# A change to a kernel

A Trainium2 kernel in raw Bass. Each change is traced through the code before it is run; then its result is given, and at the end why.

## The inputs

From the reference program:

~~~python
D_MODEL = 1024
BATCH = 1
SEQ = 256
DEPTH = 2
GRID_W = 64
CTX_LEN = 256
DIFF_HEADS = D_MODEL // 256
DIFF_QK_DIM = 64
DIFF_V_DIM = 2 * DIFF_QK_DIM
DIFF_WIDTH = DIFF_HEADS * DIFF_V_DIM
GLA_HEADS = D_MODEL // 256
GLA_DK = 64
GLA_DV = 128
GLA_WIDTH = GLA_HEADS * GLA_DV
GLA_GATE_RANK = 16
GLA_GATE_NORMALIZER = 16.0
GLA_CHUNK = 64
MIX_WIDTH = DIFF_WIDTH + GLA_WIDTH
Q_BLOCK = 128
ROPE_THETA = 10000.0
D_FF = 2816
N_EXPERTS = 8
TOP_K = 2
N_DENSE = (DEPTH + 1) // 2
N_MOE = DEPTH // 2
N_MOD = 6
EPS = 1e-6
IN_SIZES = (2 * DIFF_HEADS * DIFF_QK_DIM, 2 * DIFF_HEADS * DIFF_QK_DIM, DIFF_WIDTH, GLA_HEADS * GLA_DK, GLA_HEADS * GLA_DK, GLA_WIDTH, GLA_WIDTH, 2 * GLA_GATE_RANK)
IN_OFFSETS = tuple(int(o) for o in np.cumsum(IN_SIZES)[:-1])
N_IN = int(sum(IN_SIZES))
kernel_name = 'hybrid_diffattn_gla_moe_dit_block'
_drawn_inputs = setup_inputs
def setup_inputs(seed: int = 0) -> dict:
    key = jax.random.key(seed)
    ks = jax.random.split(key, 24)
    f32 = jnp.float32
    nrm = lambda k, shape, s: jax.random.normal(k, shape, f32) * s
    gain = lambda k, shape: 1.0 + 0.02 * jax.random.normal(k, shape, f32)
    return {
        'x': nrm(ks[0], (BATCH, SEQ, D_MODEL), 1.0),
        'c': nrm(ks[1], (BATCH, D_MODEL), 1.0),
        'ctx': nrm(ks[2], (BATCH, CTX_LEN, D_MODEL), 1.0),
        'c_ctx': nrm(ks[3], (D_MODEL,), 1.0),
        'w_mod': nrm(ks[4], (DEPTH, D_MODEL, N_MOD * D_MODEL), 0.5 * D_MODEL ** -0.5),
        'b_mod': nrm(ks[5], (DEPTH, N_MOD * D_MODEL), 0.02),
        'g_pre_mix': gain(ks[6], (DEPTH, D_MODEL)),
        'g_post_mix': gain(ks[7], (DEPTH, D_MODEL)),
        'g_pre_ffn': gain(ks[8], (DEPTH, D_MODEL)),
        'g_post_ffn': gain(ks[9], (DEPTH, D_MODEL)),
        'w_in': nrm(ks[10], (DEPTH, D_MODEL, N_IN), D_MODEL ** -0.5),
        'gla_gate_w2': nrm(ks[11], (DEPTH, 2, GLA_GATE_RANK, GLA_HEADS * GLA_DK), GLA_GATE_RANK ** -0.5),
        'gla_gate_b': nrm(ks[12], (DEPTH, 2, GLA_HEADS * GLA_DK), 0.1),
        'diff_lambda': nrm(ks[13], (DEPTH, 4, DIFF_QK_DIM), 0.1),
        'diff_subln': gain(ks[14], (DEPTH, DIFF_V_DIM)),
        'gla_onorm': gain(ks[15], (DEPTH, GLA_DV)),
        'w_out': nrm(ks[16], (DEPTH, MIX_WIDTH, D_MODEL), MIX_WIDTH ** -0.5),
        'ffn_w1': nrm(ks[17], (N_DENSE, D_MODEL, D_FF), D_MODEL ** -0.5),
        'ffn_w3': nrm(ks[18], (N_DENSE, D_MODEL, D_FF), D_MODEL ** -0.5),
        'ffn_w2': nrm(ks[19], (N_DENSE, D_FF, D_MODEL), D_FF ** -0.5),
        'router': nrm(ks[20], (N_MOE, D_MODEL, N_EXPERTS), D_MODEL ** -0.5),
        'moe_w1': nrm(ks[21], (N_MOE, N_EXPERTS, D_MODEL, D_FF), D_MODEL ** -0.5),
        'moe_w3': nrm(ks[22], (N_MOE, N_EXPERTS, D_MODEL, D_FF), D_MODEL ** -0.5),
        'moe_w2': nrm(ks[23], (N_MOE, N_EXPERTS, D_FF, D_MODEL), D_FF ** -0.5),
    }
def setup_inputs(seed=0):
    import zlib
    import numpy as np
    out = dict(_drawn_inputs(seed))
    spreads = {}
    factors = {'g_pre_mix': 3.208,
     'g_post_mix': 4.336,
     'g_post_ffn': 5.976,
     'diff_lambda': 2.978,
     'diff_subln': 4.358,
     'gla_onorm': 3.93}
    for name, (base, spread) in spreads.items():
        noise = np.random.default_rng([zlib.crc32(name.encode()), seed]).standard_normal(out[name].shape)
        drawn = base * np.exp(spread * noise) if base else spread * noise
        out[name] = __import__('jax').numpy.asarray(drawn.astype(out[name].dtype))
    for name, factor in factors.items():
        out[name] = (out[name] * factor).astype(out[name].dtype)
    return out
~~~

## The kernel

This version passes the check below. Parts that the changes do not touch are left out, as marked.

~~~python
import itertools
from contextlib import ExitStack
import concourse.bass as bass
from concourse import mybir
F32 = mybir.dt.float32
F32R = mybir.dt.float32r
I32 = mybir.dt.int32
ACT = mybir.ActivationFunctionType
ALU = mybir.AluOpType
X_AXIS = mybir.AxisListType.X
P = 128
D_MODEL, CTX, LAT, DEPTH = 1024, 256, 256, 2
T = CTX + LAT
TILES = T // P
KT = D_MODEL // P
HEADS, QK, VD = 4, 64, 128
WIDTH = HEADS * VD
RANK = 16
CHUNK = 64
# ... lines 20 to 41 left out
    at, n = {}, 0
    for stage in STAGES:
        at[stage] = n
# ... lines 45 to 48 left out
    at, n = {}, 0
# ... lines 50 to 82 left out
LAST_OF, MID_OF = (CHUNK - 1, 0), (CHUNK // 2 - 1, CHUNK // 2)
def chunk_order(d):
    n = CTX // CHUNK
# ... lines 86 to 138 left out
        for dp in range(4):
# ... lines 140 to 164 left out
A_ACTT = 22528
A_GATE = 30720
A_V, A_GV, A_GG, A_GQ, A_GK = 34816, 36864, 38912, 40960, 41984
# ... lines 168 to 172 left out
A_AM = A_GW2
# ... lines 174 to 177 left out
    at = {}
# ... lines 179 to 194 left out
HALVES = (slice(0, UNIT // 2), slice(UNIT // 2, UNIT))
# ... lines 196 to 198 left out
def build(nc, ctx, units, x_in, ctx_in, const_in, cols_in, wsm_in, gw2_in, lam_in, rope_in, out):
    def at(name, offset, shape, dt=F32):
# ... lines 201 to 215 left out
    gexp = at("gexp", A_ACTT, [P, 4, 4, T])
# ... lines 217 to 223 left out
    gv = at("gv", A_GV, [P, TILES, WIDTH])
# ... lines 225 to 251 left out
    Am = at("Am", A_AM, [P, 2, 2, P])
# ... lines 253 to 270 left out
    rank, one = at("rank", A_GL + 3000, [P, EXPERTS]), at("one", A_GL + 3008, [P, EXPERTS])
# ... lines 272 to 295 left out
    psum = nc.alloc_psum_tensor("psum", [P, BANKS, 512], F32)
# ... lines 297 to 311 left out
    def bank(key):
        return psum[:, JOBS[key] % BANKS, :]
# ... lines 314 to 404 left out
    def _(pool):
# ... lines 406 to 410 left out
        pool.memset(Am[:, :, :, :], 0.0).then_inc(sem("zeros"), 1)
# ... lines 412 to 439 left out
    def _(act):
# ... lines 441 to 451 left out
        def copy_out(key, dst, src, scale=1.0):
# ... lines 453 to 480 left out
        def mean_square(name, l, stage, tiles, src, junk, wait, some=None):
# ... lines 482 to 523 left out
        def gate_exps(l, dp):
            done = sem(f"gexp{l}")
            act.wait_ge(sem(f"gsub{l}"), 2 * dp + 2)
            lo = CTX if l == 1 else 0
            act.activation(gexp[:, 1, dp, lo:T], gexp[:, 0, dp, lo:T], ACT.Exp, scale=-1.0).then_inc(done, 1)
            act.activation(gexp[:, 2, dp, :], gexp[:, 2, dp, :], ACT.Exp).then_inc(done, 1)
            act.wait_ge(done, 4 + 3 * dp + 1)
            act.activation(gexp[:, 0, dp, lo:T], gexp[:, 0, dp, lo:T], ACT.Exp).then_inc(done, 1)
        def in_projection(l):
# ... lines 533 to 542 left out
            for u in range(IN_K):
                split_upto(U["in", l] + IN_F + u + 2)
                for g in token_pairs(l, u):
                    dst = (v, gv, gg)[u // 2][:, 2 * g:2 * g + 2, (u % 2) * 256:(u % 2 + 1) * 256]
# ... lines 547 to 554 left out
            for dp in range(4):
                wait_copied(act, ("G", l, dp))
                act.activation(gexp[:, 3, dp, :], GT[:, dp, :], ACT.Exp).then_inc(sem(f"gexp{l}"), 1)
        def attention(l):
            items = attn_items(l)
            n = len(items)
            for i in range(n + 2):
# ... lines 562 to 574 left out
                if i == 1:
                    act.wait_ge(sem(f"gsub{l}"), 8)
                    act.wait_ge(sem(f"gexp{l}"), 4)
# ... lines 578 to 760 left out
    def _(dve):
# ... lines 762 to 767 left out
        def split_upto(n):
            while split[0] <= min(n, U["moe", 1] - 1):
# ... lines 770 to 773 left out
                for half, part in enumerate(HALVES):
                    dve.wait_ge(hi_ready, 2 * SPLIT_AT[i] + half + 1)
# ... lines 776 to 830 left out
        def in_projection(l):
# ... lines 832 to 850 left out
            for dp in range(4):
# ... lines 852 to 854 left out
                lo = CTX // CHUNK if l == 1 else 0
                at_chunk = lambda i, lo: g[:, lo:, i:i + 1].to_broadcast([P, T // CHUNK - lo, CHUNK])
                dve.tensor_tensor(by_chunk(gexp[:, 0, dp, :])[:, lo:], g[:, lo:], at_chunk(MID_OF[d], lo),
                                  ALU.subtract).then_inc(sem(f"gsub{l}"), 1)
                dve.tensor_tensor(by_chunk(gexp[:, 2, dp, :]), at_chunk(LAST_OF[d], 0), g, ALU.subtract).then_inc(sem(f"gsub{l}"), 1)
        by_chunk = lambda a: a.rearrange("p (c n) -> p c n", n=CHUNK)
        def gate_products(l, dp):
            d, pair = divmod(dp, 2)
            dve.wait_ge(sem(f"gexp{l}"), 4 + 3 * (dp + 1))
            link(dve.tensor_copy(decay[:, dp, :], by_chunk(gexp[:, 3, dp, :])[:, :, LAST_OF[d]]))
            for kind, other in ((2, gkT), (0, gqT), (1, gkT), (3, gqT)):
                lo = CTX if l == 1 and kind != 2 else 0
                dve.tensor_tensor(gexp[:, kind, dp, lo:T], gexp[:, kind, dp, lo:T], other[:, pair, lo:T],
# ... lines 868 to 915 left out
        def gla(l):
# ... lines 917 to 934 left out
            for i, (h, t) in enumerate(gla_items(l)):
# ... lines 936 to 945 left out
                empties(dve.copy_predicated(Am[:, i % 2, :, :].rearrange("p d n -> p (d n)"), tri.bitcast(I32),
# ... lines 947 to 1002 left out
        for q in range(4):
            key = ("H2", q)
            part = slice((q % 2) * 512, (q % 2 + 1) * 512)
# ... lines 1006 to 1011 left out
        two = lambda i: rt[:, 2 * i:2 * i + 2]
# ... lines 1013 to 1015 left out
        key = ("LG",)
# ... lines 1017 to 1036 left out
        key = ("POS",)
# ... lines 1038 to 1054 left out
        def output(p):
            for h in range(2):
                dve.wait_ge(esem("ey_hi"), 2 * p + h + 1)
                part = slice(h * 512, (h + 1) * 512)
                dve.tensor_tensor(ey_lo[:, part], psum[:, down_bank(p, h), :], ey_hi[:, part].bitcast(F32),
                                  ALU.subtract).then_inc(esem("ey_lo"), 1)
        def added(p, n, bank_of):
            tt, part = n // 2, slice((n % 2) * 512, (n % 2 + 1) * 512)
# ... lines 1063 to 1137 left out
    def _(pe):
# ... lines 1139 to 1145 left out
        def mod_step(kind, l, j):
            key = (kind, l, j)
            if kind == "mod":
# ... lines 1149 to 1151 left out
                for k in range(KT):
                    group = slice(32 * (k % 4), 32 * (k % 4 + 1))
# ... lines 1154 to 1234 left out
                if u == G_AFTER:
                    gate_sums(l)
        def rotate(l):
            for b in range(4):
                key = ("rope", l, b)
                src = qT if b < 2 else kT
                wait_emptied(pe, key)
                for i in range(2):
                    h = 2 * (b % 2) + i
                    wait_copied(pe, ("F", l, h + (0 if b < 2 else 4)))
                    ins = pe.matmul(bank(key)[:, i * 256:(i + 1) * 256], const[:, C_PERM:C_PERM + P], src[:, h, CTX:T],
                                    start=True, stop=True)
                ins.then_inc(filled, 1)
        def attention(l):
            items = attn_items(l)
            n = len(items)
            pe.wait_ge(sem(f"roped{l}"), 4)
            for g in range(2):
                for u in range(2):
                    wait_copied(pe, ("K", l, u, g))
            for i in range(n + 2):
                if i < n:
                    h, t = items[i]
                    keys = n_keys(t)
                    for j in range(2):
                        key = ("S", l, i, j)
                        wait_emptied(pe, key)
                        r = slice(j * QK, (j + 1) * QK)
                        pe.matmul(bank(key)[:, 0:keys], qT[r, h, t * P:(t + 1) * P], kT[r, h, 0:keys], start=True,
                                  stop=True).then_inc(filled, 1)
                beside_item(l, "att", 2 * i)
                if 1 <= i <= n:
                    key, keys = ("PT", l, i - 1), n_keys(items[i - 1][1])
                    pe.wait_ge(sem(f"probs{l}"), i)
                    wait_emptied(pe, key)
                    for k in range(keys // P):
                        ins = pe.transpose(bank(key)[:, k * P:(k + 1) * P], probs[:, (i - 1) % 2, 0, k * P:(k + 1) * P], ident)
                    ins.then_inc(filled, 1)
                if i >= 2:
                    key, (h, t) = ("O", l, i - 2), items[i - 2]
                    wait_copied(pe, ("PT", l, i - 2))
                    wait_emptied(pe, key)
                    tiles = n_keys(t) // P
                    for k in range(tiles):
                        ins = pe.matmul(bank(key)[:, 0:P], probsT[:, i % 2, k * P:(k + 1) * P], v[:, k, h * P:(h + 1) * P],
                                        start=k == 0, stop=k == tiles - 1)
                    ins.then_inc(filled, 1)
                beside_item(l, "att", 2 * i + 1)
        def gla(l):
            for u in range(2, 4):
                for g in range(2):
                    wait_copied(pe, ("K", l, u, g))
            for dp in range(4):
                pair = dp % 2
                key = ("KT", l, dp)
                pe.wait_ge(sem(f"gmul{l}"), 4 * dp + 1)
                wait_emptied(pe, key)
                for t in range(TILES):
                    ins = pe.transpose(bank(key)[:, t * P:(t + 1) * P], gexp[:, 2, dp, t * P:(t + 1) * P], ident)
                ins.then_inc(filled, 1)
            for dp in range(4):
                pair = dp % 2
                wait_copied(pe, ("KT", l, dp))
                for half in range(2):
                    key = ("DS", l, dp, half)
                    wait_emptied(pe, key)
                    r = slice(half * CHUNK, (half + 1) * CHUNK)
                    for t in range(TILES):
                        for hh in range(2):
                            ins = pe.matmul(bank(key)[hh * QK:(hh + 1) * QK, t * P:(t + 1) * P],
                                            klT[r, dp, t, hh * QK:(hh + 1) * QK],
                                            gv[r, t, (2 * pair + hh) * P:(2 * pair + hh + 1) * P], start=True, stop=True)
                    ins.then_inc(filled, 1)
            pe.wait_ge(sem(f"gmul{l}"), 16)
            items = gla_items(l)
            for i in range(len(items) + 1):
                if i < len(items):
                    h, t = items[i]
                    pair, r = h // 2, slice((h % 2) * QK, (h % 2 + 1) * QK)
                    key = ("M", l, i)
# ... lines 1315 to 1322 stand in the diff
                    h, t = items[i - 1]
                    pair, r = h // 2, slice((h % 2) * QK, (h % 2 + 1) * QK)
                    key = ("OG", l, i - 1)
                    wait_copied(pe, ("M", l, i - 1))
                    if i == 1:
                        for dp in range(4):
                            for half in range(2):
# ... lines 1330 to 1337 stand in the diff
                        c = 2 * t + half
                        ins = pe.matmul(bank(key)[half * CHUNK:(half + 1) * CHUNK, 0:P],
                                        gexp[r, 3, 2 * d + pair, c * CHUNK:(c + 1) * CHUNK], states[r, 2 * d + pair, c, :],
                                        start=False, stop=n == len(parts) - 1, skip_group_check=True)
                    ins.then_inc(filled, 1)
        def out_projection(l):
            tiles = token_tiles(l, "out")
            pe.wait_ge(sem(f"merged{l}"), 2)
            for f in range(KT):
                key = ("MT", l, f)
                src = od if f < 4 else og
                wait_emptied(pe, key)
                for t in tiles:
                    ins = pe.transpose(bank(key)[:, t * P:(t + 1) * P], src[:, t, (f % 4) * P:(f % 4 + 1) * P], ident)
                ins.then_inc(filled, 1)
            for u in range(OUT_UNITS):
                s = unit(U["out", l] + u)
                for g in range(2 if l == 0 else 1):
                    key = ("Y", l, u, g)
                    wait_emptied(pe, key)
                    for i in range(2):
                        t = (2 * g if l == 0 else 2) + i
                        for k in range(KT):
                            pe.wait_ge(sem(f"act_lo_out{l}"), k + 1)
                            ins = three(bank(key)[:, i * 256:(i + 1) * 256], lambda a: acts[a][:, k, t * P:(t + 1) * P],
                                        lambda b: weights[b][:, s, k * 256:(k + 1) * 256], k == 0, k == KT - 1)
                    ins.then_inc(filled, 1)
        def dense_ffn():
            for j in range(UP_UNITS):
                s = unit(U["up", 0] + j)
                for i in range(2):
                    key = ("GU", 0, j, i)
                    wait_emptied(pe, key)
                    for k in range(KT):
                        if j == 0 and i == 0:
                            pe.wait_ge(sem("act_lo_ffn0"), k + 1)
                        ins = three(bank(key), lambda a: weights[a][:, s, k * 256 + i * P:k * 256 + (i + 1) * P],
                                    lambda b: acts[b][:, k, :], k == 0, k == KT - 1)
                    ins.then_inc(filled, 1)
            for t in range(TILES):
                for h in range(2):
                    wait_emptied(pe, ("D", 0, t, h))
            for f in range(FT):
                s = unit(U["down", 0] + f // 2)
                pe.wait_ge(sem("ffn_lo"), f + 1)
                for t in range(TILES):
                    for h in range(2):
                        c0 = (f % 2) * D_MODEL + h * 512
                        ins = three(bank(("D", 0, t, h)), lambda a: (ffn_hi, ffn_lo)[a][:, f % 2, t * P:(t + 1) * P],
                                    lambda b: weights[b][:, s, c0:c0 + 512], f == 0, f == FT - 1)
                        if f == FT - 1:
                            ins.then_inc(filled, 1)
                if f < FT - 1:
                    ins.then_inc(sem("down_tiles"), 1)
        pe.wait_ge(sem("c_ready"), 2)
        for l in range(DEPTH):
            if l == 0:
                for n, here in enumerate(mod_steps([(0, j) for j in range(MOD_A)])):
                    if n == 1:
                        pe.wait_ge(const_loaded, 16)
                    for key in here:
                        mod_step(*key)
            turn(l, "mix")
            in_projection(l)
            attention(l)
            gla(l)
            gates_on_all(l, 0)
            out_projection(l)
            gates_on_all(l, 1)
            turn(l, "ffn")
            if l == 0:
                dense_ffn()
        for q in range(4):
            key, tt = ("H2", q), q // 2
            wait_emptied(pe, key)
            for k in range(4):
                kk = 4 * (q % 2) + k
                wait_copied(pe, ("T", 1, "ffn", kk))
                ins = pe.transpose(bank(key)[:, k * P:(k + 1) * P], h2T[:, kk, tt * P:(tt + 1) * P], ident)
            ins.then_inc(filled, 1)
        key = ("LG",)
# ... lines 1419 to 1424 left out
        key = ("POS",)
# ... lines 1426 to 1526 left out
def constants():
# ... lines 1528 to 1531 left out
    same = (i[:, None] // CHUNK) == (i[None, :] // CHUNK)
# ... lines 1533 to 1553 left out
def pack(inputs):
# ... lines 1555 to 1565 left out
    for stage, l in STAGES:
# ... lines 1567 to 1581 left out
        else:
            for e in reversed(range(EXPERTS)):
                for c in range(FC):
                    both = np.concatenate([a[w][0, e][:, c * 256:(c + 1) * 256] for w in ("moe_w1", "moe_w3")], 1)
                    both = both.reshape(2, 4, P, 512)
                    for half in range(2):
                        put(both[half].transpose(1, 0, 2).reshape(P, UNIT))
# ... lines 1589 to 1625 left out
~~~

## The check

Each version is built for the chip and then run in the instruction-level simulator with its race detector on. The run must end, and the outputs must be finite and agree with the reference within bounds. A version can fail by a data race, a semaphore race, a deadlock, NaN or inf, wrong values, a read of memory that it has not written, or a refusal by the build. The simulator fills memory that was never written with NaN and refuses most reads of bytes that still belong to an earlier tile.

## Change 1, to the kernel above

~~~diff
--- before.py
+++ after.py
@@ -1315,8 +1315,11 @@
                     wait_emptied(pe, key)
                     for d in range(2):
                         dp = 2 * d + pair
-                        ins = pe.matmul(bank(key)[:, d * P:(d + 1) * P], gexp[r, 1, dp, t * P:(t + 1) * P],
-                                        gexp[r, 0, dp, t * P:(t + 1) * P], start=True, stop=True)
+                        for half in range(2):
+                            a = half * CHUNK
+                            c = slice(t * P + a, t * P + a + CHUNK)
+                            ins = pe.matmul(bank(key)[a:a + CHUNK, d * P + a:d * P + a + CHUNK], gexp[r, 1, dp, c],
+                                            gexp[r, 0, dp, c], start=True, stop=True)
                     ins.then_inc(filled, 1)
                 beside_item(l, "gla", 2 * i)
                 if i >= 1:
@@ -1330,8 +1333,10 @@
                                 wait_copied(pe, ("DS", l, dp, half))
                     wait_emptied(pe, key)
                     for d in range(2):
-                        pe.matmul(bank(key)[:, 0:P], Am[:, (i - 1) % 2, d, :], gv[:, t, h * P:(h + 1) * P],
-                                  start=d == 0, stop=False, skip_group_check=True)
+                        for half in range(2):
+                            rows = slice(half * CHUNK, (half + 1) * CHUNK)
+                            pe.matmul(bank(key)[rows, 0:P], Am[:, (i - 1) % 2, d, rows], gv[:, t, h * P:(h + 1) * P],
+                                      start=d == 0, stop=False, skip_group_check=True)
                     parts = [(half, d) for half in range(2) for d in range(2)
                              if 2 * t + half != chunk_order(d)[0]]
                     for n, (half, d) in enumerate(parts):
~~~

### Trace

1. Hunks in order.
- Hunk 1, job ("M", l, i): one matmul per direction with a [128,128] output becomes two with [64,64] outputs. Bank of that job, partitions a:a+64, columns d*128+a to d*128+a+64. Operands are the slices `gexp[r, 1, dp, c]` and `gexp[r, 0, dp, c]`. `filled` is still raised once.
- Hunk 2, job ("OG", l, i-1): one matmul per direction from `Am` becomes two, each giving 64 output rows from 64 columns of `Am`. The flags are still `start=d == 0, stop=False`. No semaphore is altered.

2. Shapes in hunk 1. For i=0, with h=0 and t=0, r=0:64. At d=0, half=0: a=0, c=0:64, output rows 0:64, columns 0:64. At half=1: a=64, c=64:128, output rows 64:128, columns 64:128. At d=1 the columns are 128:192 and 192:256. A middle trip with h=1, t=2 has r=64:128 and c=256:320, then 320:384. The last possible tile, t=3, ends at c=448:512, and T is 512. lhsT is [64,64], rhs is [64,64] and the output is [64,64], so every shape agrees. Row i of the old output was lhsT column i (a key token) and column j was a query token. The new blocks land where the old diagonal blocks stood, with the same contraction.

3. Are these placements legal? The row start is 0 or 64, from `r`. The output start is 0 or 64. The Trainium skill (TensorE: Matmul & The Clock Gate) allows tile positions taken from operand start partitions at 0/32/64/96. The DS job already pairs `klT[r, ...]` with output rows `hh * QK`, so 64 by 64 tiles at all four positions are built. Both operands of each new matmul start on the same partition, since both use `r`. This closes.

4. Does a later start=True in the M bank destroy an earlier block? The order is (d0,h0), (d0,h1), (d1,h0), (d1,h1), all with start=True. The third clears written bits in quadrants 0 and 1 of the bank, where block (d0,h0) already sits. The Trainium skill (PSUM — Partial Sum Buffer) says bits are cleared, not data, and nothing accumulates afterwards in this job. All four blocks survive.

5. Can the two column tiles or row tiles collide? Within one M job h is fixed, so `r` is fixed and there is one row tile. The two halves are different column tiles on disjoint partitions, which the PSUM page permits in one bank at once. The next job uses its own bank under `wait_emptied`. No conflict arises.

6. What about the half of the M bank that is no longer written? Rows 0:64, columns 64:128, for example, keep old data. The reader is `dve.copy_predicated(Am[:, i % 2, :, :].rearrange("p d n -> p (d n)"), tri.bitcast(I32),` whose source line is left out; its destination spans 256 columns, so the source must cover the off-diagonal blocks. Two questions follow: are those bytes initialised, and are they selected?

7. Initialised? The DS jobs of the same layer precede M: four dp by two halves gives eight jobs. Each writes rows `hh * QK` for hh=0,1 and columns for t=0..3, that is all 128 partitions and 512 columns. The bank is `JOBS[key] % BANKS`; the job numbering is left out, but eight DS jobs in sequence cover eight banks. KT, PT and in-projection jobs also write wide areas earlier. With this order, the leftover bytes are written values rather than NaN. They belong to the single tensor `psum`, allocated once, so no earlier tile's ownership is involved. Reading bytes whose bits are clear is not peculiar to M: the KT and DS jobs issue repeated start writes in a bank and are read afterwards.

8. Is that leftover read ordered? DVE waits for the M job to be filled, and matmuls complete in program order by the Trainium skill (TensorE page). So the DS write in that bank is complete before the M increment. The next writer waits for the bank to be emptied, through `empties(...)` on the same copy. The increment sits on the last matmul, `ins` of d=1, half=1. No race is seen.

9. Selected? The masks `tri` are built in `constants()`, where `same = (i[:, None] // CHUNK) == (i[None, :] // CHUNK)` is printed; the line that combines it is left out. The algebra fixes the matter independently. `gexp` kinds 0 and 1 are measured from each chunk's own middle (`at_chunk(MID_OF[d], lo)`), so a cross-chunk product has mismatched references and would be wrong if used. Cross-chunk terms come from `states`. A correct version must therefore mask off-diagonal blocks. They stay at the zeros of `pool.memset(Am[:, :, :, :], 0.0)`, and a predicated copy leaves them alone, so stale PSUM values never enter.

10. Hunk 2 by hand. For item 0, slot 0, d=0, half=0: lhsT is `Am[:, 0, 0, 0:64]`, [128,64]; rhs is `gv[:, t, ...]`, [128,128]; the output is bank rows 0:64, columns 0:128. Half=1 takes columns 64:128 of `Am` to rows 64:128. `Am` columns are queries, so the output rows match. The contraction still runs over all 128 keys, the other chunk's being zero. `wait_copied(pe, ("M", l, i - 1))` still stands before both.

11. Does the second start=True erase the first half's accumulation? The sequence is (d0,h0) start, (d0,h1) start, (d1,h0) add, (d1,h1) add, then the state matmuls with start=False. The first start clears quadrants 0 and 1; the second clears quadrants 2 and 3 only, since it writes partitions 64:128. The zero region is bank times written quadrants (PSUM page). Bits for rows 0:64 therefore remain set, and d=1 adds onto both halves. The columns are 0:128 throughout, and the state matmuls write `[half * CHUNK:(half + 1) * CHUNK, 0:P]` within bits already set. 64 is a quadrant boundary.

12. Does the mix of row extents bring a new hazard? A K=128 matmul is followed by a K=64 one on `r` in the same bank. The old text had that same succession at these rows. The four new matmuls all span the full row extent and do not form separate row tiles. The groups carry `skip_group_check=True`, which covers the two open groups and the stop on only the final state matmul.

13. Names. `c` in hunk 1 is a slice and is reassigned as `c = 2 * t + half` before its later use; `rows` and `a` have no later reader in the printed code; `r` is recomputed in the second branch; `half` is rebound by `for n, (half, d)`. Nothing leaks.

14. Weighing. The riskiest new access is the DVE read of off-diagonal M bytes now left from earlier jobs; the full-bank DS writes close its initialisation, and the mask over zeroed `Am` closes its values. The second risk, the per-half start, closes by the quadrant rule. What remains open is the unseen mask line and the job numbering. The forecast is a pass.

Verdict before the run: it passes the check (chance of passing: 88 in 100).

### Result

The version passed the check. It also gave the right result on a Trainium2 chip.

## Why change 1 passed

A near version failed with a data race:

~~~text
PsumBankConflict: PSUM bank conflict (core 0): PE WRITE(psum) and the earlier PE WRITE(psum) both use PSUM bank 6, partitions 64-95, and nothing orders them: the earlier instruction is PE instruction #1426 and engine PE is only synchronized with PE instructions through #1408. PSUM collision: two Tensor Engine matmuls from different row tiles (stationary operands at SBUF partitions 64 and 0, tiling mode 64x64) write the same PSUM bank quadrant (partitions 64-127 and 64-127) without ordering. The PE array runs different row tiles of one tiling mode concurrently; on trn2 this is NRT error 1004 (PSUM_COLLISION) at 4 or more fp32 columns per matmul and silently wrong sums at 1-2 columns.
[cut]
~~~

From that version to this one:

~~~diff
--- before.py
+++ after.py
@@ -1336,5 +1336,5 @@
                         for half in range(2):
                             rows = slice(half * CHUNK, (half + 1) * CHUNK)
-                            pe.matmul(bank(key)[rows, 0:P], Am[rows, (i - 1) % 2, d, rows], gv[rows, t, h * P:(h + 1) * P],
+                            pe.matmul(bank(key)[rows, 0:P], Am[:, (i - 1) % 2, d, rows], gv[:, t, h * P:(h + 1) * P],
                                       start=d == 0, stop=False, skip_group_check=True)
                     parts = [(half, d) for half in range(2) for d in range(2)
~~~

The easiest place to break is the OG bank. For an even head the state matmul uses `gexp[r, 3, ...]` with `r` starting at SBUF partition 0 and, for the second chunk, writes output rows 64:128. The first of these follows the `Am` matmuls with no wait between them.

The near version sliced the contraction too: `Am[rows, (i - 1) % 2, d, rows]`. For the second half its stationary operand starts at partition 64 and it also writes rows 64:128. The message names exactly this shape: stationary operands at 64 and 0, tiling mode 64x64, both on partitions 64-127. The pair is likely that `Am` matmul and an even head's state matmul, since the message gives no source lines.

This version keeps `Am[:, (i - 1) % 2, d, rows]` with `gv[:, t, ...]`. All 128 rows of the array take part, so no `Am` matmul is a row tile of that mode. The other half of `Am` must be zero for the sum to be right; its memset is printed, the mask is not.

The rule that different row tiles of one tiling mode may not write one bank and quadrant unordered comes from the message and from the Trainium skill (PSUM — Partial Sum Buffer). The values survive the two starts because `rows` ends on a quadrant boundary, by the same page.

The M job keeps one `r`, hence one row tile per bank.

The trace in hindsight. The forecast was right. Step 12 decided it: the new `Am` matmuls "span the full row extent and do not form separate row tiles", which is exactly what the near version lost. Step 5 closes the same risk for the M bank, and step 11 recounts correctly: `rows` clears quadrants 0 and 1, then 2 and 3. Step 7 rested on left-out job numbering and on a guess that eight DS jobs "cover eight banks"; step 9 inferred the mask, because its combining line is not printed. The passing run and the correct chip result settle both doubts in effect: no unwritten byte stopped the simulator and no leftover value reached the output.

To carry over. When a matmul that accumulates into a shared PSUM bank is narrowed, check the contraction slice apart from the output slice: a half-height contraction makes it a row tile, which must not meet another row tile of that tiling mode in one bank and quadrant without ordering.
